# A change to a kernel

A Trainium2 kernel in raw Bass. Each change is traced through the code before it is run; then its result is given, and at the end why.

## The inputs

From the reference program:

~~~python
D_MODEL = 1024
BATCH = 1
SEQ = 1024
DEPTH = 2
N_HEADS = 16
HEAD_DIM = 64
ROPE_THETA = 10000.0
RMS_EPS = 1e-6
NEG_INF = -1e30
BIG = 1e30
NSA_KV_GROUPS = 2
CMP_BLOCK = 32
CMP_STRIDE = 16
CMP_HIDDEN = 256
SEL_BLOCK = 64
SEL_TOP_N = 16
WINDOW = 512
NSA_Q_BLOCK = 32
DSA_KV_RANK = 256
IDX_HEADS = 8
IDX_DIM = 64
DSA_TOP_K_MAX = 256
DSA_Q_BLOCK = 128
D_FF = 2816
CONV_WIDTH = 3
NSA_Q_W = N_HEADS * HEAD_DIM
NSA_KV_W = NSA_KV_GROUPS * HEAD_DIM
NSA_IN_W = NSA_Q_W + 6 * NSA_KV_W + 3 * N_HEADS
DSA_IN_W = N_HEADS * HEAD_DIM + DSA_KV_RANK + IDX_HEADS * IDX_DIM + IDX_DIM + IDX_HEADS
N_NSA = (DEPTH + 1) // 2
N_DSA = DEPTH // 2
kernel_name = "hybrid_nsa_dsa_convffn_trunk"
_drawn_inputs = setup_inputs
def setup_inputs(seed: int = 0) -> dict:
    key = jax.random.key(seed)
    ks = jax.random.split(key, 20)
    dh = HEAD_DIM
    def nrm(k, shape, scale):
        return jax.random.normal(k, shape, dtype=jnp.float32) * scale
    return {
        "x": nrm(ks[0], (BATCH, SEQ, D_MODEL), 1.0),
        "norm_g": 1.0 + nrm(ks[1], (DEPTH, 4, D_MODEL), 0.02),
        "nsa_w_in": nrm(ks[2], (N_NSA, D_MODEL, NSA_IN_W), D_MODEL ** -0.5),
        "nsa_cmp_pe_k": nrm(ks[3], (N_NSA, CMP_BLOCK, dh), 0.1),
        "nsa_cmp_w1_k": nrm(ks[4], (N_NSA, CMP_BLOCK * dh, CMP_HIDDEN), (CMP_BLOCK * dh) ** -0.5),
        "nsa_cmp_w2_k": nrm(ks[5], (N_NSA, CMP_HIDDEN, dh), CMP_HIDDEN ** -0.5),
        "nsa_cmp_pe_v": nrm(ks[6], (N_NSA, CMP_BLOCK, dh), 0.1),
        "nsa_cmp_w1_v": nrm(ks[7], (N_NSA, CMP_BLOCK * dh, CMP_HIDDEN), (CMP_BLOCK * dh) ** -0.5),
        "nsa_cmp_w2_v": nrm(ks[8], (N_NSA, CMP_HIDDEN, dh), CMP_HIDDEN ** -0.5),
        "nsa_w_out": nrm(ks[9], (N_NSA, N_HEADS * dh, D_MODEL), (N_HEADS * dh) ** -0.5),
        "dsa_w_in": nrm(ks[10], (N_DSA, D_MODEL, DSA_IN_W), D_MODEL ** -0.5),
        "dsa_kv_norm": 1.0 + nrm(ks[11], (N_DSA, DSA_KV_RANK), 0.02),
        "dsa_w_uk": nrm(ks[12], (N_DSA, DSA_KV_RANK, dh), DSA_KV_RANK ** -0.5),
        "dsa_w_uv": nrm(ks[13], (N_DSA, DSA_KV_RANK, dh), DSA_KV_RANK ** -0.5),
        "dsa_w_out": nrm(ks[14], (N_DSA, N_HEADS * dh, D_MODEL), (N_HEADS * dh) ** -0.5),
        "ffn_w_up": nrm(ks[15], (DEPTH, D_MODEL, 2 * D_FF), D_MODEL ** -0.5),
        "ffn_conv_w": nrm(ks[16], (DEPTH, CONV_WIDTH, 2 * D_FF), CONV_WIDTH ** -0.5),
        "ffn_conv_b": nrm(ks[17], (DEPTH, 2 * D_FF), 0.02),
        "ffn_w_down": nrm(ks[18], (DEPTH, D_FF, D_MODEL), D_FF ** -0.5),
    }
def setup_inputs(seed=0):
    import zlib
    import numpy as np
    out = dict(_drawn_inputs(seed))
    spreads = {}
    factors = {'nsa_cmp_pe_k': 2.682, 'dsa_kv_norm': 4.97}
    for name, (base, spread) in spreads.items():
        noise = np.random.default_rng([zlib.crc32(name.encode()), seed]).standard_normal(out[name].shape)
        drawn = base * np.exp(spread * noise) if base else spread * noise
        out[name] = __import__('jax').numpy.asarray(drawn.astype(out[name].dtype))
    for name, factor in factors.items():
        out[name] = (out[name] * factor).astype(out[name].dtype)
    return out
~~~

## The kernel

This version passes the check below. Parts that the changes do not touch are left out, as marked.

~~~python
import concourse.bass as bass
from concourse import mybir
from collections import namedtuple
from contextlib import ExitStack
F32 = mybir.dt.float32
F32R = mybir.dt.float32r
BF16 = mybir.dt.bfloat16
I32 = mybir.dt.int32
I16 = mybir.dt.int16
U16 = mybir.dt.uint16
ALU = mybir.AluOpType
ACT = mybir.ActivationFunctionType
AX = mybir.AxisListType
P = 128
T = 1024
D = 1024
DT = D // P
HALF = 512
QT = T // P
NH = 16
DH = 64
# ... lines 22 to 31 left out
class WeightPlan:
# ... lines 33 to 36 left out
        self.last_done = [None, None, None]
# ... lines 38 to 43 left out
        self.last_done[split] = done
        self.n += 1
        return info
    def loop(self, slots, count, free, done):
        period = len(slots)
        infos = []
        for b, (raw, split) in enumerate(slots):
# ... lines 51 to 55 left out
            before = sum(1 for c in same_raw if c <= b)
# ... lines 57 to 59 left out
        for b, (raw, split) in enumerate(slots):
# ... lines 61 to 64 left out
        return infos
# ... lines 66 to 72 stand in the diff
    for kb in range(4 * hf + 4):
        low = max(kb, 4 * hf)
        high = 4 * hf + 3 if kind == "full" else min(kb + 4, 4 * hf + 3)
        diag = kb >= 4 * hf
        far = kind == "near" and high == kb + 4
# ... lines 78 to 99 stand in the diff
        for kind in kinds:
            for h in range(2):
                if kind == "cmp":
                    peaks.append(Peak(r, kind, h, 0, 0))
                else:
                    peaks += [Peak(r, kind, h, ii, c) for ii in range(4)
                              for c in range(1 + order[r][1])]
    return peaks
# ... lines 108 to 132 stand in the diff
        seen, pending = -1, []
# ... lines 134 to 136 left out
        for x, p in enumerate(self.peaks):
            if p.r == 0:
                step = -1
            else:
                us = when[x] if p.r < 3 else max(when[x], self.begin[self.ends[p.r - 3] + 1] + 5.0)
# ... lines 142 to 153 left out
        self.total = {r: sum(p.r <= r for p in self.peaks) for r in range(ROUNDS)}
        cmp_peaks = "cmp" in self.kinds
        self.extra = {r: (2 * (r + 1) if cmp_peaks else 0) + sum(hf for _, hf in self.order[:r + 1])
                      for r in range(ROUNDS)}
# ... lines 158 to 165 stand in the diff
            if (rb + 1) % self.nb == 0:
# ... lines 167 to 169 left out
        for r in range(ROUNDS):
# ... lines 171 to 176 stand in the diff
        if g + 1 < GROUPS:
# ... lines 178 to 180 left out
def trunk(nc, A, out):
    ctx = ExitStack()
    with ctx:
        def semaphore(name):
            return ctx.enter_context(nc.semaphore(name))
# ... lines 186 to 188 left out
        HL = sb("HL", [P, DT, T], F32R)
        WR = sb("WR", [P, 2, T], F32)
        WH = sb("WH", [P, 3, T], F32R)
        WL = sb("WL", [P, 3, T], F32R)
        COLS = sb("COLS", [P, 98], F32)
        IDENT = sb("IDENT", [P, P], F32)
        ONES = sb("ONES", [P, P], F32)
# ... lines 196 to 201 left out
        SQ = [sb("SQ_a", [P, 2, DT, HALF], F32, scope)]
        RT = [sb("RT_a", [P, 2, HALF], F32, scope)]
        ROWS = sb("ROWS", [P, 4, P], F32, scope)
        CONV = sb("CONV", [P, 3, P], F32, scope)
        scope.close()
        N = {}
        scope = ExitStack()
        for name, shape, dt in (
                ("IDB", [P, P], BF16), ("MZ", [P, 5 * P], BF16), ("CMPM", [P, QT, P], BF16),
# ... lines 211 to 217 stand in the diff
        for name, shape, dt in (
# ... lines 219 to 225 left out
            N[name] = sb("n_" + name, shape, dt, inner)
        blocks = ExitStack()
# ... lines 228 to 230 left out
        for name, dt in (("QFQ", F32), ("ROTQ", F32), ("QHQ", F32R), ("QLQ", F32R)):
            N[name] = sb("n_" + name, [P, 2, HALF], dt, queries)
# ... lines 233 to 246 stand in the diff
        FF = []
# ... lines 248 to 266 left out
        M = {}
# ... lines 268 to 274 stand in the diff
        M["WKVF"] = sb("m_WKVF", [P, 2, P], F32, latents)
# ... lines 276 to 285 left out
            M[name] = sb("m_" + name, shape, dt, scope)
# ... lines 287 to 291 left out
            M[name] = sb("m_" + name, shape, dt, inner)
# ... lines 293 to 297 left out
            M[name] = sb("m_" + name, shape, F32R, latents)
        latents.close()
        ranks = ExitStack()
        for name, dt in (("HI", I16), ("LO", U16)):
            M[name] = sb("m_" + name, [P, 33, P], dt, ranks)
# ... lines 303 to 309 stand in the diff
        def bank(b):
            return PS[:, b, :]
# ... lines 312 to 316 left out
        plan = WeightPlan()
# ... lines 318 to 324 left out
        qk = semaphore("a_qk")
        up_mm = semaphore("f_up")
        down_mm = semaphore("f_dn")
        plans = [AttentionPlan(("full", "near", "cmp"), 0.0, [(r // 2, r % 2) for r in range(ROUNDS)]),
                 AttentionPlan(("full",), 0.08, [(r % PAIRS, r // PAIRS) for r in range(ROUNDS)])]
# ... lines 330 to 336 stand in the diff
        L0["kv"] = [plan.one(n % 2, n % 3, (k0_mm, 2 * n + 2)) for n in range(7)]
# ... lines 338 to 346 left out
        F = [ffn_plan(0)]
        L1 = {}
# ... lines 349 to 355 left out
        def load(sp, info, src, shape=None, it=0):
            if info["raw_before"] is not None:
                sp.wait_ge(w_split, at(info["raw_before"], it) + 1)
            dst = WR[:, info["raw"], :]
            if shape:
                dst = dst.rearrange("p (k n) -> p k n", k=shape)
            sp.dma_start(dst, src).then_inc(w_raw[info["raw"]], 16)
        def split(pool, info, it=0, after=False):
            r, s = info["raw"], info["split"]
            if after:
                pool.wait_ge(w_split, info["n"])
            pool.wait_ge(w_raw[r], at(info["landed"], it))
            if info["free"] is not None:
                sem, value, step = (*info["free"], 0)[:3]
                pool.wait_ge(sem, value + step * it if step else value)
            nc.gpsimd.tensor_tensor(TOUCH[:, :], WR[:, r, 0:1], WR[:, r, 0:1], ALU.mult)
            nc.gpsimd.tensor_scalar(WH[:, s, :], WR[:, r, :], 1.0, 0.0, ALU.mult,
                                    ALU.add).then_inc(w_hi, 1)
            pool.wait_ge(w_hi, at(info["n"], it) + 1)
            nc.gpsimd.tensor_tensor(WL[:, s, :], WR[:, r, :], WH[:, s, :].bitcast(F32),
                                    ALU.subtract).then_inc(w_split, 1)
        def high_split_act(act, info):
            r, x = info["raw"], info["split"]
            act.wait_ge(w_raw[r], info["landed"])
            act.wait_ge(*info["free"])
            act.wait_ge(w_hi, info["n"])
            nc.scalar.activation(WH[:, x, :], WR[:, r, :], ACT.Copy).then_inc(w_hi, 1)
        def low_split_dve(dve, info):
            r, x = info["raw"], info["split"]
            dve.wait_ge(w_hi, info["n"] + 1)
            dve.wait_ge(w_split, info["n"])
            nc.vector.tensor_tensor(WL[:, x, :], WR[:, r, :], WH[:, x, :].bitcast(F32),
                                    ALU.subtract).then_inc(w_split, 1)
# ... lines 389 to 396 left out
        def project(dst, info, hf, k0=0, k1=DT):
# ... lines 398 to 550 left out
                last.then_inc(n_sum[hf], 1)
# ... lines 552 to 557 stand in the diff
        a_slot = [semaphore(f"a_slot{x}") for x in range(3)]
        a_chain = [semaphore(f"a_chain{x}") for x in range(3)]
        class Layer:
            def __init__(self, n, B, ns, infos, keys, group):
# ... lines 562 to 565 left out
                before = plans[:n]
                nb = sum(x.nb for x in before)
# ... lines 568 to 579 stand in the diff
                self.hl0 = ROUNDS * n
# ... lines 581 to 586 stand in the diff
                return self.slot0[r % 3] + 80 * (r // 3) + 80
# ... lines 588 to 592 left out
        def rotate_act(dst, src, scale=1.0):
# ... lines 594 to 609 left out
        def query_high(r, h, c0=0, w=HALF):
            return WH[:, r % 3, h * HALF + c0:h * HALF + c0 + w]
        def query_low(r, h, c0=0, w=HALF):
            return WL[:, r % 3, h * HALF + c0:h * HALF + c0 + w]
        def triangle(a):
            return a.B["MZ"][:, 4 * P:5 * P]
        def mask_tile(a, i, kb, count):
            first = i * (i + 1) // 2 + kb
            return a.B["MASK"][:, first:first + count, :].rearrange("p b n -> p (b n)")
# ... lines 619 to 626 left out
        def load_queries_sp(sp, a, r):
            s = r % 3
            k = 2 * a.order[r][0] + a.order[r][1]
# ... lines 630 to 636 stand in the diff
                dst = WH[64 * half:64 * half + 64, s, :].bitcast(F32).rearrange("d (h t) -> d h t", h=2)
                sp.dma_start(dst, high).then_inc(a_slot[s], 16)
            dst = WL[64:128, s, :].bitcast(F32).rearrange("d (h t) -> d h t", h=2)
            sp.dma_start(dst, low).then_inc(a_slot[s], 16)
        def rows_sp(sp, a, r):
            sp.wait_ge(a_me, a.me0 + r + 1)
            n = 4 * a.nb
            for h in range(2):
                sp.dma_start(
                    WL[0:a.nb, r % 3, h * HALF:(h + 1) * HALF].bitcast(F32).rearrange("b (i q) -> b i q", i=4),
                    a.B["MT"][h * n:(h + 1) * n, r % 2, :]).then_inc(a_slot[r % 3], 16)
        def peak_pe(pe, a, y, x):
            p = a.plan.peaks[x]
            if x == 0 or a.plan.peaks[x - 1].r != p.r:
                pe.wait_ge(a_slot[p.r % 3], a.queries_in(p.r))
# ... lines 652 to 663 left out
        def ring_pe(pe, a, step):
            for y in a.plan.ring_at.get(step, ()):
# ... lines 666 to 674 left out
                else:
                    pe.wait_ge(a_md, a.md0 + a.plan.total[x])
# ... lines 677 to 756 stand in the diff
                act.wait_ge(a_slot[(r - 2) % 3], a.rows_in(r - 2))
# ... lines 758 to 777 stand in the diff
            else:
                act.wait_ge(a_tt, a.tt0 + (a.nb - 1) * (r + 1))
# ... lines 780 to 782 left out
        def attention_act(act, a):
            plan = a.plan
            queries_saved(act, a)
            for s in range(-1, plan.steps):
                if s == -1:
# ... lines 788 to 803 stand in the diff
                    output_high_act(act, a, r)
        def peak_dve(dve, a, y, x):
            p = a.plan.peaks[x]
            B, r, nb, hf = a.B, p.r, a.nb, a.order[p.r][1]
# ... lines 808 to 811 left out
            if p.kind == "cmp":
                src = PS[:, 3 + y % 3, 0:4 * DH].rearrange("p (i n) -> p i n", i=4)
                mask = B["CMPM"][:, 4 * hf:4 * hf + 4, 0:DH]
                dst = B["CS"][:, p.h, :].rearrange("p (i n) -> p i n", i=4)
                if r >= 1:
                    dve.wait_ge(a_mc, a.mc0 + a.plan.extra[r - 1])
                nc.vector.tensor_tensor(dst, src, mask, ALU.add).then_inc(a_md, 1)
# ... lines 819 to 861 left out
        def apply_dve(dve, a, rb):
            slot, r, b = rb % a.ns, rb // a.nb, rb % a.nb
            T, TMP = a.B["T"][:, r % 2, :], a.B["TMP"][:, :]
# ... lines 865 to 869 left out
            nc.vector.tensor_tensor(T if b == 0 else TMP, a.B["OP"][:, slot, :], a.B["RB"][:, slot, :],
                                    ALU.mult).then_inc(a_tm, 1)
# ... lines 872 to 878 left out
            nc.vector.tensor_tensor(dst, a.B["T"][:, r % 2, :],
                                    HH[:, m, tokens(hf)].bitcast(F32),
                                    ALU.subtract).then_inc(a_hl, 1)
        def attention_dve(dve, a):
# ... lines 883 to 886 left out
            for s in range(-1, plan.steps):
                for y in plan.ring_at.get(s, ()):
                    what, x = plan.ring[y]
                    if what == "peak":
                        peak_dve(dve, a, y, x)
                        r = plan.peaks[x].r
                        if a.order[r][1] and x + 1 == plan.total[r]:
# ... lines 894 to 899 stand in the diff
                    apply_dve(dve, a, rb)
                for r in plan.low_at.get(s, ()):
                    output_low_dve(dve, a, r)
# ... lines 903 to 908 stand in the diff
                load(sp, a.infos["out"][k], wout(k), DT)
            queries_saved(sp, a)
            for s in range(-1, plan.steps):
                for r in plan.loads_at.get(s, ()):
# ... lines 913 to 925 stand in the diff
                    sp.dma_start(r_save[a.n][rb].rearrange("h (p j) -> p h j", j=4),
                                 a.B["R5"][:, slot, :, :]).then_inc(a_chain[slot], 16)
                for rb in plan.spread_at.get(s, ()):
                    slot = rb % a.ns
                    sp.wait_ge(a_chain[slot], a.chained(rb, 1))
                    for h in range(2):
# ... lines 932 to 939 stand in the diff
                load(sp, a.infos["out"][k], wout(k % DT), DT)
        def outproj_pe(pe, a, n):
            for k in range(2 * DT):
                if k % DT == 0:
# ... lines 944 to 949 stand in the diff
# ... lines 950 to 953 left out
        def outproj_act(act, a, n):
            site = 2 * n + 1
            squares, highs = {2: (0, 3), 3: (3, 6), 4: (6, 8)}, {6: (0, 4), 7: (4, 8)}
            for k in range(2 * DT):
                hf, m = k // DT, k % DT
                act.wait_ge(out_mm, 16 * n + k + 1)
                if k == 0:
                    act.wait_ge(a_hl, a.hl0 + ROUNDS)
# ... lines 962 to 1388 left out
        def prep0_act(act):
# ... lines 1390 to 1395 left out
            for u in range(15):
# ... lines 1397 to 1434 left out
                if u >= 1 and (u - 1) // 2 in VAL_TILES:
                    j, hf = (u - 1) // 2, (u - 1) % 2
                    v = 2 * VAL_TILES[j] + hf
# ... lines 1438 to 1444 stand in the diff
            for half in range(2):
# ... lines 1446 to 1494 left out
        def prep0_dve(dve):
# ... lines 1496 to 1502 left out
            nc.vector.memset(N["VC"][:, :, :], 0.0)
# ... lines 1504 to 1512 stand in the diff
            nc.vector.memset(N["KSB"][0:1, :, :].bitcast(F32), -1.0)
            nc.vector.memset(N["KWB"][0:2, :, :].bitcast(F32), -1.0)
            nc.vector.memset(N["KCB"][0:3, :, DH:2 * DH].bitcast(F32), -1.0).then_inc(S["zero"], 1)
            dve.wait_ge(S["zero"], 2)
            nc.vector.memset(N["KWB"][0:1, :, :].bitcast(F32), 0.0)
            nc.vector.memset(N["KCB"][0:2, :, DH:2 * DH].bitcast(F32), 0.0).then_inc(S["zero"], 1)
            dve.wait_ge(S["zero"], 3)
# ... lines 1520 to 1524 left out
            keys = 0
            for u in range(15):
                if u < 14 and u // 2 in KEY_TILES:
# ... lines 1528 to 1531 left out
                    QF, ROT = N["QF"], N["ROT"]
# ... lines 1533 to 1576 left out
            QF, ROT = (N[x][:, 0:P].rearrange("p (g n) -> p g n", g=2) for x in ("QF", "ROT"))
# ... lines 1578 to 1584 left out
            nc.vector.tensor_tensor(N["KCA"][64:128, :, DH:2 * DH], QF[64:128],
                                    N["KCB"][64:128, :, DH:2 * DH].bitcast(F32),
                                    ALU.subtract).then_inc(a_ready, 1)
            for k in range(ROUNDS + 1):
# ... lines 1589 to 1600 left out
                if k < ROUNDS:
                    dve.wait_ge(a_t1, a.q0 + k + 1)
                    dve.wait_ge(a_t2, a.q0 + k + 1)
                    nc.vector.tensor_tensor(N["QFQ"][:, k % 2, :], N["QFQ"][:, k % 2, :],
                                            N["ROTQ"][:, k % 2, :], ALU.add).then_inc(a_qf, 1)
# ... lines 1606 to 1609 left out
        sem1 = {name: semaphore("k1_" + name) for name in (
            "consts", "wkv", "ev", "rope", "rh", "rl", "vtr", "vdone", "sq", "sum", "root", "cn",
# ... lines 1612 to 1618 stand in the diff
            return M["VT"][:, 0, :] if k % 2 else M["QF"][:, 0:HALF]
# ... lines 1620 to 1773 left out
        def prep1_act(act):
# ... lines 1775 to 1809 left out
                                     ACT.Copy).then_inc(S["rh"], 1)
# ... lines 1811 to 1817 stand in the diff
            for hf in range(2):
# ... lines 1819 to 1887 left out
                    last = nc.scalar.activation(tile_of("MASK", i), tile_of("HI" if bit < 15 else "LO", i),
                                                ACT.Sign, bias=M["CAND"][:, i - 2:i - 1], scale=-1.0,
                                                accum_out=M["CNT"][:, i - 2:i - 1])
# ... lines 1891 to 1911 left out
            nc.scalar.activation(tile_of("MASK", i), tile_of("MASK", i), ACT.Copy,
                                 scale=MASKED).then_inc(sem1["mask"], 1)
# ... lines 1914 to 1927 left out
                    nc.vector.tensor_scalar(tile_of("MASK", i), tile_of(source, i), CAND[:, i - 2:i - 1],
                                            None, ALU.is_lt, ALU.add, accum_out=CNT[:, i - 2:i - 1])
# ... lines 1930 to 1956 left out
            nc.vector.scalar_tensor_tensor(out=tile_of("MASK", i), in0=Z, scalar=thr, in1=equal,
                                           op0=ALU.is_lt, op1=ALU.add).then_inc(sem1["nonsel"], 1)
            dve.wait_ge(sem1["nonsel"], i - 1)
        def prep1_dve(dve):
# ... lines 1961 to 1984 left out
                nc.vector.tensor_tensor(M["KDA"][64:128, 0, tok], QF[0:64, 0:HALF],
                                        M["KDA"][0:64, 0, tok].bitcast(F32),
                                        ALU.subtract).then_inc(S["rl"], 1)
            def accumulate(j, n):
# ... lines 1989 to 1993 left out
                nc.vector.scalar_tensor_tensor(
                    out=tile_of("Z", i), in0=M["R"][:, n % 2, 0:(i + 1) * P],
                    scalar=M["WI"][:, i, 2 * j + h:2 * j + h + 1], in1=tile_of("Z", i), op0=ALU.mult,
                    op1=ALU.add).then_inc(S["acc"], 1)
            dve.wait_ge(saved, 32)
# ... lines 1999 to 2005 stand in the diff
# ... lines 2006 to 2079 left out
                last = nc.vector.tensor_scalar(tile_of("MASK", i), tile_of("Z", i), 0.0, None, ALU.is_ge,
                                               ALU.add, accum_out=CNT[:, i - 2:i - 1])
# ... lines 2082 to 2094 left out
                last = nc.vector.tensor_scalar(tile_of("MASK", i), tile_of("HI", i), M["TA"][:, i - 2:i - 1],
                                               None, ALU.is_gt, ALU.add, accum_out=CNT[:, i - 2:i - 1])
# ... lines 2097 to 2183 left out
        @block.gpsimd
# ... lines 2185 to 2196 stand in the diff
                act.wait_ge(x_tr, n + 1)
# ... lines 2198 to 2329 left out
~~~

## The check

Each version is built for the chip and then run in the instruction-level simulator with its race detector on. The run must end, and the outputs must be finite and agree with the reference within bounds. A version can fail by a data race, a semaphore race, a deadlock, NaN or inf, wrong values, a read of memory that it has not written, or a refusal by the build. The simulator fills memory that was never written with NaN and refuses most reads of bytes that still belong to an earlier tile.

## Change 1, to the kernel above

~~~diff
--- before.py
+++ after.py
@@ -66,7 +66,8 @@
 def at(value, it):
     return value[0] + value[1] * it if isinstance(value, tuple) else value
 ROUNDS = 2 * PAIRS
-Unit = namedtuple("Unit", "r kind h kb c0 w diag far first last g rb")
+PARTS = 6
+Item = namedtuple("Item", "r kind kb c0 w diag far first last rb u px")
 Peak = namedtuple("Peak", "r kind h ii c")
 def key_blocks(hf, kind):
     blocks = []
@@ -78,22 +79,18 @@
         blocks.append((kb, (low - 4 * hf) * P, (high - low + 1) * P, diag, far))
     blocks.sort(key=lambda b: b[2] < HALF)
     return blocks
-def attention_units(kinds, order):
-    units, groups = [], 0
+def attention_items(kinds, order):
+    items = []
     for r in range(ROUNDS):
         for n, kind in enumerate(kinds):
             rb = r * len(kinds) + n
             if kind == "cmp":
-                units.append(Unit(r, kind, 0, 0, 0, HALF, False, False, True, True, groups, rb))
-                groups += 2
+                items.append(Item(r, kind, 0, 0, HALF, False, False, True, True, rb, 0, None))
                 continue
-            for h in range(2):
-                blocks = key_blocks(order[r][1], kind)
-                for x, (kb, c0, w, diag, far) in enumerate(blocks):
-                    units.append(Unit(r, kind, h, kb, c0, w, diag, far, x == 0, x == len(blocks) - 1,
-                                      groups, rb))
-                groups += 1
-    return units
+            blocks = key_blocks(order[r][1], kind)
+            for x, (kb, c0, w, diag, far) in enumerate(blocks):
+                items.append(Item(r, kind, kb, c0, w, diag, far, x == 0, x == len(blocks) - 1, rb, 0, None))
+    return items
 def attention_peaks(kinds, order):
     peaks = []
     for r in range(ROUNDS):
@@ -108,25 +105,50 @@
 class AttentionPlan:
     def __init__(self, kinds, dense, order):
         self.kinds, self.nb, self.order = kinds, len(kinds), order
-        self.units, self.peaks = attention_units(kinds, order), attention_peaks(kinds, order)
-        self.NU = len(self.units)
+        self.items, self.peaks = attention_items(kinds, order), attention_peaks(kinds, order)
+        self.NI = len(self.items)
+        self.closes = {x.rb: s for s, x in enumerate(self.items) if x.last}
+        self.divisor_step = {rb: s + 2 for rb, s in self.closes.items()}
+        self.divisors_at = {}
+        for rb, s in self.divisor_step.items():
+            self.divisors_at.setdefault(s, []).append(rb)
+        self.number()
         self.begin = [0.0]
-        for u in self.units:
-            cost = 3.4 if u.kind == "cmp" else max(0.7, 1.6 * u.w / HALF + dense * u.w / P)
-            self.begin.append(self.begin[-1] + cost)
-        self.opens = {r: min(x for x, u in enumerate(self.units) if u.r == r) for r in range(ROUNDS)}
-        self.ends = {r: max(x for x, u in enumerate(self.units) if u.r == r) for r in range(ROUNDS)}
-        self.closes = {u.rb: x for x, u in enumerate(self.units) if u.last}
+        for s, x in enumerate(self.items):
+            cost = 2.1 if x.kind == "cmp" else max(1.1, 2.2 * x.w / HALF + 2 * dense * x.w / P)
+            self.begin.append(self.begin[-1] + cost + 0.9 * len(self.divisors_at.get(s, ())))
+        self.opens = {r: min(s for s, x in enumerate(self.items) if x.r == r) for r in range(ROUNDS)}
+        self.ends = {r: max(s for s, x in enumerate(self.items) if x.r == r) for r in range(ROUNDS)}
+        self.last_unit = {r: max(x.u + (x.kind != "cmp") for x in self.items if x.r == r) for r in range(ROUNDS)}
         self.place_peaks()
         self.place_chains()
+    def number(self):
+        unit, parts = 0, 0
+        self.divisor_unit = {}
+        for s in range(-1, self.NI + 2):
+            if s + 1 < self.NI:
+                x = self.items[s + 1]
+                paired = x.kind != "cmp"
+                self.items[s + 1] = x._replace(u=unit, px=None if x.first else parts)
+                unit += 1 + paired
+                parts += 0 if x.first else 2
+            for rb in self.divisors_at.get(s, ()):
+                self.divisor_unit[rb] = unit
+                unit += 1
+        self.units, self.parts = unit, parts
+        self.added, total = {}, 0
+        for x in self.items:
+            total += 0 if x.first else 2
+            self.added[x.rb] = total
+        self.part_item = [s for s, x in enumerate(self.items) if not x.first for _ in range(2)]
     def step(self, us):
         if us >= self.begin[-1]:
-            return self.NU + int((us - self.begin[-1]) / 1.5)
+            return self.NI + int((us - self.begin[-1]) / 1.5)
         return max(sum(b <= us for b in self.begin) - 1, 0)
     def place_peaks(self):
         when, t = [0.0] * len(self.peaks), float("inf")
         for x in reversed(range(len(self.peaks))):
-            due = self.begin[max(self.opens[self.peaks[x].r] - 2, 0)] - 7.0
+            due = self.begin[max(self.opens[self.peaks[x].r] - 1, 0)] - 7.0
             t = min(t - 0.85, due)
             when[x] = t
         self.ring, self.ring_at, self.peak_at = [], {}, {}
@@ -158,8 +180,8 @@
     def place_chains(self):
         self.sums_at, self.apply_at, self.low_at, self.spread_at, self.rows_at, self.loads_at = (
             {} for _ in range(6))
-        for rb, x in self.closes.items():
-            t = self.begin[x + 1]
+        for rb, s in self.divisor_step.items():
+            t = self.begin[min(s + 1, self.NI)] + 1.5 * max(s + 1 - self.NI, 0)
             self.sums_at.setdefault(self.step(t + 4.5), []).append(rb)
             self.spread_at.setdefault(self.step(t + 7.0), []).append(rb)
             self.apply_at.setdefault(self.step(t + 11.5), []).append(rb)
@@ -171,6 +193,7 @@
             s = -1 if r < 3 else self.ends[r - 3] - 1
             self.loads_at.setdefault(s, []).append(r)
         self.steps = 1 + max(max(x) for x in (self.sums_at, self.apply_at, self.low_at, self.spread_at))
+        self.weights_at = {self.ends[13] + 2: 0, self.ends[14] + 2: 1, self.ends[15] + 1: 2}
 def ffn_order():
     order = [("up", 0, t) for t in range(4)]
     for g in range(GROUPS):
@@ -211,7 +234,7 @@
                 ("KSA", [P, 2, T], F32R), ("KSB", [P, 2, T], F32R),
                 ("KWA", [P, 2, T], F32R), ("KWB", [P, 2, T], F32R),
                 ("KCA", [P, 2, 3 * DH], F32R), ("KCB", [P, 2, 3 * DH], F32R),
-                ("VS", [P, 2, QT, P], F32), ("VW", [P, 2, QT, P], F32), ("VC", [P, 2, P], F32),
+                ("VS", [P, 2, QT, DH], F32), ("VW", [P, 2, QT, DH], F32), ("VC", [P, 2, P], F32),
                 ("ONB", [P, P], F32), ("G4", [P, 2, 3 * NH, 4], F32)):
             N[name] = sb("n_" + name, shape, dt, scope)
         inner = ExitStack()
@@ -233,14 +256,14 @@
         queries.close()
         inner.close()
         inner = ExitStack()
-        def attention_buffers(B, prefix, ns, nb):
+        def attention_buffers(B, prefix, ns, na):
             for name, shape, dt in (
-                    ("PX", [P, 4, HALF], F32), ("OP", [P, ns, HALF], F32), ("DR", [P, ns, HALF], F32),
+                    ("PX", [P, PARTS, HALF], F32), ("ACC", [P, na, HALF], F32), ("OP", [P, ns, HALF], F32), ("DR", [P, ns, HALF], F32),
                     ("RB", [P, ns, HALF], F32), ("T", [P, 2, HALF], F32), ("TMP", [P, HALF], F32),
                     ("R4", [P, ns, 2, 4], F32), ("R5", [P, ns, 2, 4], F32), ("NM", [P, 2, P], F32),
                     ("MT", [P, 2, P], F32), ("CS", [P, 2, 4 * DH], F32), ("JUNK", [P, 2, HALF], BF16)):
                 B[name] = sb(prefix + name, shape, dt, inner)
-        attention_buffers(N, "n_", 3, 3)
+        attention_buffers(N, "n_", 3, 5)
         inner.close()
         scope.close()
         Y = []
@@ -268,7 +291,7 @@
         scope = ExitStack()
         for name, shape, dt in (
                 ("IDB", [P, P], BF16), ("MZ", [P, 5 * P], BF16),
-                ("KDA", [P, 1, T], F32R), ("KDB", [P, 1, T], F32R), ("V", [P, 1, QT, P], F32)):
+                ("KDA", [P, 1, T], F32R), ("KDB", [P, 1, T], F32R), ("V", [P, 1, QT, DH], F32)):
             M[name] = sb("m_" + name, shape, dt, scope)
         latents = ExitStack()
         M["CH"] = sb("m_CH", [P, 2, T], F32R, latents)
@@ -303,7 +326,7 @@
         ranks.close()
         inner.close()
         inner = ExitStack()
-        attention_buffers(M, "m_", 2, 1)
+        attention_buffers(M, "m_", 2, 4)
         inner.close()
         scope.close()
         PS = ctx.enter_context(nc.psum_tensor("PS", [P, 8, HALF], F32))
@@ -330,7 +353,7 @@
         def attention_weights(n, infos, first):
             infos["q"] = [plan.one((first + m) % 2, (first + m) % 3, (proj, 16 * n + 2 * m + 2))
                           for m in range(PAIRS)]
-            plan.last_done = [(qk, n * plans[0].NU + plans[n].ends[r] + 1) for r in (15, 13, 14)]
+            plan.last_done = [(qk, n * plans[0].units + plans[n].last_unit[r] + 1) for r in (15, 13, 14)]
             infos["out"] = [plan.one((k + 1) % 2, (k + 1) % 3, (out_mm, 16 * n + k + 1))
                             for k in range(2 * DT)]
         L0 = {}
@@ -552,6 +575,7 @@
         a_rot, a_t1, a_t2, a_qf, a_qhi, a_qlo, a_ready, a_pk, a_md, a_mc, a_me, a_ex, a_pv, a_ov = (
             semaphore("a_" + x) for x in ("rot", "t1", "t2", "qf", "qhi", "qlo", "ready", "pk", "md",
                                           "mc", "me", "ex", "pv", "ov"))
+        a_added = semaphore("a_added")
         a_rc, a_rr, a_tm, a_tt, a_hh, a_hl = (
             semaphore("a_" + x) for x in ("rc", "rr", "tm", "tt", "hh", "hl"))
         a_saved = [semaphore(f"a_saved{x}") for x in range(2)]
@@ -568,12 +592,13 @@
                 self.q0 = ROUNDS * n
                 self.saved0 = 32 * PAIRS * n
                 self.ready0 = 5 * n
-                self.qk0 = sum(x.NU for x in before)
+                self.qk0 = sum(x.units for x in before)
+                self.pv0 = sum(x.NI for x in before)
+                self.added0 = sum(x.parts for x in before)
                 self.pk0 = sum(len(x.ring) for x in before)
                 self.md0 = sum(len(x.peaks) for x in before)
                 self.mc0 = sum(x.extra[ROUNDS - 1] for x in before)
                 self.me0 = ROUNDS * n
-                self.ov0 = 2 * ROUNDS * nb
                 self.rb0 = ROUNDS * nb
                 self.rc0 = sum(ROUNDS * x.nb for x in before if x.nb > 1)
                 self.tt0 = sum(ROUNDS * (x.nb - 1) for x in before)
@@ -581,6 +606,14 @@
                 self.slot0 = [80 * n * len(range(x, ROUNDS, 3)) for x in range(3)]
                 self.chain0 = [80 * sum(len(range(x, ROUNDS * p.nb, s)) for p, s in zip(before, (3, 2)))
                                for x in range(3)]
+            def probabilities(self, x, h):
+                if not x.first:
+                    return self.B["PX"][:, (x.px + h) % PARTS, 0:x.w]
+                slot = 2 * (x.rb % self.nb) + h if self.nb > 1 else 2 * (x.rb % 2) + h
+                return self.B["ACC"][:, slot, :]
+            def total(self, rb, h):
+                slot = 2 * (rb % self.nb) + h if self.nb > 1 else 2 * (rb % 2) + h
+                return self.B["ACC"][:, slot, :]
             def queries_in(self, r):
                 return self.slot0[r % 3] + 80 * (r // 3) + 48
             def rows_in(self, r):
@@ -630,7 +663,7 @@
             if r < 3:
                 sp.wait_ge(proj, a.q0 + 2 * PAIRS)
             else:
-                sp.wait_ge(qk, a.qk0 + a.plan.ends[r - 3] + 1)
+                sp.wait_ge(qk, a.qk0 + a.plan.last_unit[r - 3] + 1)
             high = qh_save[k].rearrange("(h d) t -> d h t", h=2)
             low = ql_save[k].rearrange("(h d) t -> d h t", h=2)
             for half in range(2):
@@ -677,80 +710,117 @@
                     pe.wait_ge(a_mc, a.mc0 + a.plan.extra[x])
                     nc.tensor.transpose(PS[:, 3 + y % 3, 0:P], a.B["NM"][:, x % 2, :],
                                         IDENT[:, :]).then_inc(a_pk, 1)
-        def scores_pe(pe, a, u):
-            n = a.plan.units[u]
-            B, g, hf = a.B, a.group(a.order[n.r][0]), a.order[n.r][1]
-            if u == a.plan.opens[n.r]:
-                pe.wait_ge(a_slot[n.r % 3], a.rows_in(n.r))
+        def bank_free(pe, a, u):
             if u >= 3:
                 pe.wait_ge(a_ex, a.qk0 + u - 2)
-            dst = PS[:, u % 3, 0:n.w]
+        def scores_pe(pe, a, s):
+            n = a.plan.items[s]
+            B, g, hf = a.B, a.group(a.order[n.r][0]), a.order[n.r][1]
+            if s == a.plan.opens[n.r]:
+                pe.wait_ge(a_slot[n.r % 3], a.rows_in(n.r))
             if n.kind == "cmp":
+                u = n.u
+                bank_free(pe, a, u)
                 for h in range(2):
                     c = DH * (1 - h)
-                    nc.tensor.matmul(dst, B["KCA"][:, g, c:c + P], query_high(n.r, h),
+                    nc.tensor.matmul(bank(u % 3), B["KCA"][:, g, c:c + P], query_high(n.r, h),
                                      start=h == 0, stop=False)
-                    nc.tensor.matmul(dst, B["KCB"][:, g, c:c + P], query_low(n.r, h),
+                    nc.tensor.matmul(bank(u % 3), B["KCB"][:, g, c:c + P], query_low(n.r, h),
                                      start=False, stop=False)
                 for ii in range(4):
                     last = nc.tensor.matmul(PS[:, u % 3, ii * P:(ii + 1) * P],
                                             B["CMPM"][:, 4 * hf + ii, :], B["IDB"][:, :],
                                             start=False, stop=ii == 3)
-            else:
-                KA, KB = (B[x] for x in a.keys[n.kind][0:2])
-                keys = slice(n.kb * P, (n.kb + 1) * P)
-                masks = []
-                for ii in range(n.c0 // P, (n.c0 + n.w) // P):
-                    i = 4 * hf + ii
-                    if "MASK" in B and i >= 2:
-                        masks.append((ii, mask_tile(a, i, n.kb, 1)))
-                    elif i == n.kb:
-                        masks.append((ii, triangle(a)))
-                    elif n.far and i == n.kb + 4:
-                        masks.append((ii, B["MZ"][:, 0:P]))
-                nc.tensor.matmul(dst, KA[:, g, keys], query_high(n.r, n.h, n.c0, n.w),
+                last.then_inc(qk, 1)
+                return
+            KA, KB = (B[x] for x in a.keys[n.kind][0:2])
+            keys = slice(n.kb * P, (n.kb + 1) * P)
+            masks = []
+            for ii in range(n.c0 // P, (n.c0 + n.w) // P):
+                i = 4 * hf + ii
+                if "MASK" in B and i >= 2:
+                    masks.append((ii, mask_tile(a, i, n.kb, 1)))
+                elif i == n.kb:
+                    masks.append((ii, triangle(a)))
+                elif n.far and i == n.kb + 4:
+                    masks.append((ii, B["MZ"][:, 0:P]))
+            for h in range(2):
+                u = n.u + h
+                bank_free(pe, a, u)
+                dst = PS[:, u % 3, 0:n.w]
+                nc.tensor.matmul(dst, KA[:, g, keys], query_high(n.r, h, n.c0, n.w),
                                  start=True, stop=False)
-                last = nc.tensor.matmul(dst, KB[:, g, keys], query_low(n.r, n.h, n.c0, n.w),
+                last = nc.tensor.matmul(dst, KB[:, g, keys], query_low(n.r, h, n.c0, n.w),
                                         start=False, stop=not masks)
                 for x, (ii, mask) in enumerate(masks):
                     o = ii * P - n.c0
                     last = nc.tensor.matmul(PS[:, u % 3, o:o + P], mask, B["IDB"][:, :],
                                             start=False, stop=x == len(masks) - 1)
+                last.then_inc(qk, 1)
+        def values_pe(pe, a, s):
+            n = a.plan.items[s]
+            B, g = a.B, a.group(a.order[n.r][0])
+            b = 6 + n.rb % 2
+            if n.first and n.rb >= 2:
+                pe.wait_ge(a_ov, a.rb0 + n.rb - 1)
+            if n.kind == "cmp":
+                pe.wait_ge(a_ex, a.qk0 + n.u + 1)
+                nc.tensor.matmul(bank(b), B["VC"][:, g, :], a.probabilities(n, 0), start=True,
+                                 stop=True).then_inc(a_pv, 1)
+                return
+            pe.wait_ge(a_ex, a.qk0 + n.u + 2)
+            V = B[a.keys[n.kind][2]]
+            for h in range(2):
+                last = nc.tensor.matmul(PS[64 * h:64 * h + 64, b, n.c0:n.c0 + n.w], V[:, g, n.kb, :],
+                                        a.probabilities(n, h), start=n.first, stop=n.last)
+            last.then_inc(a_pv, 1)
+        def divisors_pe(pe, a, rb):
+            u = a.plan.divisor_unit[rb]
+            bank_free(pe, a, u)
+            if a.plan.kinds[rb % a.nb] == "cmp":
+                nc.tensor.matmul(bank(u % 3), a.B["ONB"][:, :], a.total(rb, 0), start=True,
+                                 stop=True).then_inc(qk, 1)
+                return
+            pe.wait_ge(a_added, a.added0 + a.plan.added[rb])
+            for h in range(2):
+                last = nc.tensor.matmul(PS[64 * h:64 * h + 64, u % 3, :], ONES[:, 0:DH], a.total(rb, h),
+                                        start=True, stop=True)
             last.then_inc(qk, 1)
-        def values_pe(pe, a, u):
-            n = a.plan.units[u]
-            B, g = a.B, a.group(a.order[n.r][0])
-            pe.wait_ge(a_ex, a.qk0 + u + 1)
-            probs = B["PX"][:, u % 4, 0:n.w]
-            if n.kind == "cmp":
-                if n.g:
-                    pe.wait_ge(a_ov, a.ov0 + n.g)
-                nc.tensor.matmul(bank(6), B["VC"][:, g, :], probs, start=True, stop=True)
-                last = nc.tensor.matmul(bank(7), B["ONB"][:, :], probs, start=True, stop=True)
-            else:
-                if n.first and n.g >= 2:
-                    pe.wait_ge(a_ov, a.ov0 + n.g - 1)
-                V = B[a.keys[n.kind][2]]
-                last = nc.tensor.matmul(PS[:, 6 + n.g % 2, n.c0:n.c0 + n.w], V[:, g, n.kb, :], probs,
-                                        start=n.first, stop=n.last)
-            last.then_inc(a_pv, 1)
         def attention_pe(pe, a):
             pe.wait_ge(a_ready, a.ready0 + 5)
+            plan = a.plan
             ring_pe(pe, a, -1)
-            for u in range(2):
-                scores_pe(pe, a, u)
-            for s in range(a.plan.NU):
-                if s + 2 < a.plan.NU:
-                    scores_pe(pe, a, s + 2)
+            scores_pe(pe, a, 0)
+            for s in range(plan.NI + 2):
+                if s + 1 < plan.NI:
+                    scores_pe(pe, a, s + 1)
                 ring_pe(pe, a, s)
-                values_pe(pe, a, s)
-        def exp_act(act, a, u):
-            n = a.plan.units[u]
-            act.wait_ge(qk, a.qk0 + u + 1)
-            if u >= 4:
-                act.wait_ge(a_pv, a.qk0 + u - 3)
-            nc.scalar.activation(a.B["PX"][:, u % 4, 0:n.w], PS[:, u % 3, 0:n.w],
-                                 ACT.Exp).then_inc(a_ex, 1)
+                if s < plan.NI:
+                    values_pe(pe, a, s)
+                for rb in plan.divisors_at.get(s, ()):
+                    divisors_pe(pe, a, rb)
+        def exp_act(act, a, s):
+            n = a.plan.items[s]
+            for h in range(1 if n.kind == "cmp" else 2):
+                if not n.first and n.px + h >= PARTS:
+                    act.wait_ge(a_pv, a.pv0 + a.plan.part_item[n.px + h - PARTS] + 1)
+                    act.wait_ge(a_added, a.added0 + n.px + h - PARTS + 1)
+                act.wait_ge(qk, a.qk0 + n.u + h + 1)
+                nc.scalar.activation(a.probabilities(n, h), PS[:, (n.u + h) % 3, 0:n.w],
+                                     ACT.Exp).then_inc(a_ex, 1)
+        def add_pool(pool, a, s):
+            n = a.plan.items[s]
+            if n.first:
+                return
+            if a.plan.items[s - 1].first:
+                pool.wait_ge(a_pv, a.pv0 + s)
+            for h in range(2):
+                x = n.px + h
+                pool.wait_ge(a_ex, a.qk0 + n.u + h + 1)
+                if x >= 2:
+                    pool.wait_ge(a_added, a.added0 + x - 1)
+                total = a.total(n.rb, h)[:, n.c0:n.c0 + n.w]
+                nc.gpsimd.tensor_tensor(total, total, a.probabilities(n, h), ALU.add).then_inc(a_added, 1)
         def rows_act(act, a, y, r):
             act.wait_ge(a_pk, a.pk0 + y + 1)
             if r >= 2:
@@ -758,20 +828,16 @@
             n = 8 * a.nb
             nc.scalar.activation(a.B["MT"][0:n, r % 2, :], PS[0:n, 3 + y % 3, 0:P],
                                  ACT.Copy).then_inc(a_me, 1)
-        def evict_act(act, a, u):
-            n = a.plan.units[u]
-            slot = n.rb % a.ns
-            act.wait_ge(a_pv, a.qk0 + u + 1)
-            if n.h == 0 and n.rb >= a.ns:
-                act.wait_ge(a_tm, a.rb0 + n.rb - a.ns + 1)
-            OP, DR = a.B["OP"], a.B["DR"]
-            if n.kind == "cmp":
-                nc.scalar.activation(OP[:, slot, :], bank(6), ACT.Copy)
-                nc.scalar.activation(DR[:, slot, :], bank(7), ACT.Copy).then_inc(a_ov, 2)
-            else:
-                b, o = 6 + n.g % 2, 64 * n.h
-                nc.scalar.activation(DR[o:o + 1, slot, :], PS[64:65, b, :], ACT.Copy)
-                nc.scalar.activation(OP[o:o + 64, slot, :], PS[0:64, b, :], ACT.Copy).then_inc(a_ov, 1)
+        def evict_act(act, a, rb):
+            slot = rb % a.ns
+            act.wait_ge(a_pv, a.pv0 + a.plan.closes[rb] + 1)
+            if rb >= a.ns:
+                act.wait_ge(a_tm, a.rb0 + rb - a.ns + 1)
+            nc.scalar.activation(a.B["OP"][:, slot, :], bank(6 + rb % 2), ACT.Copy).then_inc(a_ov, 1)
+        def divisors_act(act, a, rb):
+            u = a.plan.divisor_unit[rb]
+            act.wait_ge(qk, a.qk0 + u + 1)
+            nc.scalar.activation(a.B["DR"][:, rb % a.ns, :], bank(u % 3), ACT.Copy).then_inc(a_ex, 1)
         def output_high_act(act, a, r):
             if a.nb == 1:
                 act.wait_ge(a_tm, a.rb0 + r + 1)
@@ -788,16 +854,19 @@
                     for y in plan.ring_at[-1]:
                         if plan.ring[y][0] == "rows":
                             rows_act(act, a, y, plan.ring[y][1])
-                    for u in range(2):
-                        exp_act(act, a, u)
+                    exp_act(act, a, 0)
                     continue
-                if s + 2 < plan.NU:
-                    exp_act(act, a, s + 2)
+                if s + 1 < plan.NI:
+                    exp_act(act, a, s + 1)
                 for y in plan.ring_at.get(s, ()):
                     if plan.ring[y][0] == "rows":
                         rows_act(act, a, y, plan.ring[y][1])
-                if s < plan.NU and plan.units[s].last:
-                    evict_act(act, a, s)
+                if s < plan.NI and plan.items[s].last:
+                    evict_act(act, a, plan.items[s].rb)
+                for rb in plan.divisors_at.get(s, ()):
+                    divisors_act(act, a, rb)
+                if s in plan.weights_at:
+                    high_split_act(act, a.infos["out"][plan.weights_at[s]])
                 if a.n == 1 and s in LATE_MASKS:
                     mask_act(act, LATE_MASKS[s])
                 for r in plan.low_at.get(s, ()):
@@ -894,6 +963,8 @@
                             join_peaks_dve(dve, a, r)
                 if a.n == 1 and s in LATE_MASKS:
                     mask_dve(dve, LATE_MASKS[s])
+                if s in plan.weights_at:
+                    low_split_dve(dve, a.infos["out"][plan.weights_at[s]])
                 for rb in plan.sums_at.get(s, ()):
                     sums_dve(dve, a, rb)
                 for rb in plan.apply_at.get(s, ()):
@@ -903,6 +974,8 @@
         def attention_pool(pool, a):
             pool.wait_ge(proj, a.q0 + 2 * PAIRS)
             nc.gpsimd.memset(WL[0:64, :, :].bitcast(F32), 0.0).then_inc(a_ready, 1)
+            for s in range(a.plan.NI):
+                add_pool(pool, a, s)
         def attention_sp(sp, a, wout, layer_no):
             plan = a.plan
             for k in range(2):
@@ -913,13 +986,15 @@
                     load_queries_sp(sp, a, r)
                 for r in plan.rows_at.get(s, ()):
                     rows_sp(sp, a, r)
-                if 0 <= s < plan.NU and s == plan.closes[plan.units[s].rb]:
-                    rb = plan.units[s].rb
+                for rb in plan.divisors_at.get(s, ()):
                     slot = rb % a.ns
-                    sp.wait_ge(a_ov, a.ov0 + 2 * (rb + 1))
+                    sp.wait_ge(a_ex, a.qk0 + plan.divisor_unit[rb] + 1)
                     for h in range(2):
                         sp.dma_start(a.B["R4"][:, slot, h, :],
                                      a.B["DR"][64 * h:64 * h + 1, slot, :]).then_inc(a_chain[slot], 16)
+                if plan.weights_at.get(s - 2) in (0, 1):
+                    k = 2 + plan.weights_at[s - 2]
+                    load(sp, a.infos["out"][k], wout(k), DT)
                 for rb in plan.sums_at.get(s, ()):
                     slot = rb % a.ns
                     sp.wait_ge(a_rr, a.rb0 + rb + 1)
@@ -932,8 +1007,6 @@
                         sp.dma_start(a.B["RB"][64 * h:64 * h + 64, slot, :],
                                      r_save[a.n][rb, h:h + 1, :].broadcast_to([64, HALF])
                                      ).then_inc(a_chain[slot], 16)
-            for k in range(2, 4):
-                load(sp, a.infos["out"][k], wout(k), DT)
             sp.wait_ge(a_hl, a.hl0 + ROUNDS)
             sp.dma_start(XT[layer_no + 1][:, :, :], x_save).then_inc(restored, 16)
             for k in range(4, 2 * DT):
@@ -944,6 +1017,8 @@
                     pe.wait_ge(a_hl, a.hl0 + (a.first_half if k == 0 else ROUNDS))
                 pe.wait_ge(w_split, a.infos["out"][k]["n"] + 1)
                 pe.wait_ge(out_ev, 16 * n + k + 1)
+                if k == 0:
+                    pe.wait_ge(a_ex, a.qk0 + a.plan.units)
                 project(bank(k % 4), a.infos["out"][k], k // DT).then_inc(out_mm, 1)
                 if k == DT:
                     stat_pe(pe, 2 * n + 1, "post", 0)
@@ -1438,7 +1513,7 @@
                     act.wait_ge(S["vtr"], v + 1)
                     blocks = bank(4 + v % 2)
                     V = N["VS"] if j == 3 else N["VW"]
-                    nc.scalar.activation(V[:, :, 4 * hf:4 * hf + 4, 0:DH],
+                    nc.scalar.activation(V[:, :, 4 * hf:4 * hf + 4, :],
                                          blocks.rearrange("p (b g d) -> p g b d", b=4, g=2),
                                          ACT.Copy).then_inc(S["gex"], 1)
             act.wait_ge(S["w2"], 32)
@@ -1504,9 +1579,7 @@
             nc.vector.memset(N["KCA"][:, :, :].bitcast(F32), 0.0)
             nc.vector.memset(N["KCB"][:, :, :].bitcast(F32), 0.0)
             nc.vector.memset(N["KSB"][0:64, :, :].bitcast(F32), 0.0)
-            nc.vector.memset(N["KWB"][0:64, :, :].bitcast(F32), 0.0)
-            nc.vector.memset(N["VS"][:, :, :, DH:P], 1.0)
-            nc.vector.memset(N["VW"][:, :, :, DH:P], 1.0).then_inc(S["zero"], 1)
+            nc.vector.memset(N["KWB"][0:64, :, :].bitcast(F32), 0.0).then_inc(S["zero"], 1)
             dve.wait_ge(S["zero"], 1)
             nc.vector.memset(N["ONB"][0:64, 0:64], 1.0)
             nc.vector.memset(N["ONB"][64:128, 64:128], 1.0)
@@ -1612,7 +1685,7 @@
             "wh", "wl", "ch", "cl", "kv", "chain", "rot", "t1", "sc", "rel",
             "acc", "cand", "sgn", "signed", "nonsel", "mask", "turn0", "turn1")}
         LATENT_UNITS = [(0, 0), (1, 0), (2, 0), (0, 1), (1, 1), (2, 1), (3, 0), (3, 1)]
-        LATE_MASKS = {3: 4, 14: 5, 25: 6, 36: 7}
+        LATE_MASKS = {2: 4, 7: 5, 13: 6, 19: 7}
         ACT_TILES = (6, 7)
         DVE_TILES = (2, 3, 4, 5)
         def query_value(k):
@@ -1811,7 +1884,7 @@
             def values(hf):
                 act.wait_ge(S["vtr"], 3 + hf)
                 nc.scalar.activation(
-                    M["V"][:, 0, 4 * hf:4 * hf + 4, 0:DH],
+                    M["V"][:, 0, 4 * hf:4 * hf + 4, :],
                     bank(4 + hf).rearrange("p (b n) -> p b n", b=4)[:, :, 64:128],
                     ACT.Copy).then_inc(S["cn"], 1)
             act.wait_ge(saved, 32)
@@ -1999,7 +2072,6 @@
             for hf in range(2):
                 normalized(dve, hf, 2)
             nc.vector.memset(M["MZ"][:, 0:4 * P], 0.0)
-            nc.vector.memset(M["V"][:, :, :, DH:P], 1.0)
             nc.vector.memset(M["Z"][:, :, :], 0.0)
             link1(dve, nc.vector.memset(M["KDB"][0:64, :, :].bitcast(F32), 0.0))
             nc.vector.memset(M["KDB"][0:1, :, :].bitcast(F32), -1.0)
@@ -2185,12 +2257,8 @@
         def _(pool):
             prep0["pool"](pool)
             attention_pool(pool, A0)
-            for x in L0["out"][0:3]:
-                split(pool, x)
             prep1["pool"](pool)
             attention_pool(pool, A1)
-            for x in L1["out"][0:3]:
-                split(pool, x)
         @block.scalar
         def _(act):
             for n in range(1, 16, 2):
~~~

### Trace

1. Hunks in order.
   - Plan: `Unit` becomes `Item`. One full or near item owns two units (h=0,1), a cmp item one, and each rb adds a divisor unit at step close+2.
   - `begin`, peak due times and chain times change, and `weights_at` is new.
   - VS, VW and V shrink to DH columns. PX has 6 slots. ACC is new (5 slots in layer 0, 4 in layer 1).
   - `last_done` uses `last_unit`. `a_added`, `pv0` and `added0` are new, and `ov0` goes.
   - PE: bank u%3 for scores and divisors, bank 6+rb%2 for values. ACT: exp, evict, divisor copy. Pool: adds.
   - Out weights 0..2 are split by ACT and DVE inside attention, and loads 2 and 3 move into the SP loop.
   - outproj has one more wait. The ones memsets go. LATE_MASKS becomes {2,7,13,19}. The Pool splits are removed.

2. Numbering against issue order. `number()` gives item s+1 its units, then the divisors at s. PE does `scores_pe(0)`, then per s: scores s+1, values s, divisors at s. ACT does exp s+1, then `divisors_act`. The largest divisor step is NI-1+2 = NI+1, inside `range(plan.NI + 2)`. `a_ex` rises once per unit in that order, so `a_ex >= qk0+u-2` means unit u-3 has left bank u%3. The counts agree.

3. Can ACC be overwritten early? `exp_act` on a first item waits only on `qk`. Layer 0: full closes at c, its divisor is at PE step c+2, near (at least 4 items) and cmp follow, and the next full opens at c+6 or later, scored at step c+5. Layer 1, two slots per parity: rb+2 opens at c+5, scored at c+4, after c+2. The Trainium skill's TensorE page says matmuls complete in program order, so that `qk` covers the divisor's read, and the divisor had waited for `a_added`. Cmp uses slot 4 of 5, with a longer distance. Closed.

4. Are first blocks full width? Full kb=0 has w=512. Near hf=0 kb=0 has 512. Near hf=1 kb=0 has 128, but the sort puts `w < HALF` last, so kb=3 leads. The whole ACC slot is written before any add.

5. Pool adds. The item after a first waits `a_pv >= pv0+s`, so values of the first item have read ACC. Each add waits for exp through `a_ex`, and for part x-2 through `a_added >= added0+x-1`, the same half's previous add. All operands are F32 in SBUF, legal for Pool. PX part 6 (slot 0) waits for PE on `part_item[0]` and for `a_added >= 1`, so both readers are covered. A later part follows the same formula.

6. PSUM values. h=0 writes partitions 0:64 and h=1 writes 64:128 of bank 6+rb%2, each with `start=n.first`. The Trainium skill's PSUM page says a first matmul clears bits by bank and the quadrants it writes, so h=1 does not clear h=0. The bank is reused after `a_ov >= rb0+rb-1`, which is the eviction of rb-2, now one increment per rb. The divisor pair follows the same split. M=64 outputs start at 0 or 64, which is legal.

7. Who writes the divisor inputs? ONES is an existing F32 [P,P] constant, and its fill is in left-out lines. The cmp divisor uses ONB and ACC slot 4, whose exp the cmp values already awaited. DR gets the whole bank, and rows 0 and 64 feed R4. For cmp, ONB's two blocks give each head's sum. SP waits on `a_ex` at the divisor unit. OP was evicted two steps earlier on ACT's FIFO, so apply, after the chain, is behind it.

8. OP and DR reuse. `evict_act` waits `a_tm` for rb-ns, and `divisors_act` comes later on ACT. Could this deadlock with `apply_at`? Layer 1: t=begin[6]=13.36, +11.5=24.86, and begin[12]=24.27, so apply of rb 0 is DVE step 12 while ACT evicts rb 2 at step 11. PE scores item 13 at step 12 and needs only exp of item 12, which ACT issued at step 11 before the evict. DVE can therefore reach 12. Eight steps on, evict of rb 4 at 19 needs apply at 20. `mask_dve(7)` at 19 stands before it; the visible tail waits on DVE's own `nonsel`, and the rest is left out.

9. Do the splits cross that dependency? Layer 0, near r13 closing at c: ends[13]=c+1, ends[14]=c+10. The cmp evict at c+10 needs cmp r13's apply: t=begin[c+4], items c+4..c+10 cost 10.35 plus one divisor 0.9 = 11.25, below 11.5, so apply is at DVE step c+11. `low_split_dve` is at c+12, after it. It clears by one step. The split at c+3 meets only older evicts.

10. Split slots. out[0] writes slot 1 after r13, out[1] slot 2 after r14, out[2] slot 0 after r15, matching `last_done` (15,13,14). `last_unit` includes h=1. The high split waits raw, `free` and `w_hi`; the low split waits `w_hi` n+1 and `w_split` n. SP loads k=2 at ends[13]+4, after the split of out[0] at ends[13]+2, and k=3 at ends[14]+4 after out[1]. ACT needs k=2 at ends[15]+1. No cycle. Pool's later splits were already behind splits 3..15 done elsewhere.

11. Tail. outproj starts on bank 0. Divisor units used banks 0..2, and the new wait `a_ex >= qk0+units` frees them all. Layer 1's `pv0`, `added0`, `qk0` and `rb0` sum NI, parts, units and 48; each counter has those increments.

12. Space, layer 0. HH (its line is left out, taken as 32 KiB like HL) with HL, WR, WH and WL is 96 KiB; constants about 1.4; key, value and mask scope 49.5; attention 12+10+6+6+6+4+2+6.2 = 52.2. About 199 of 208 KiB, net growth 6. Small left-out buffers remain, and a refusal is not indicated. Layer 1 is smaller here, though where Z and `equal` lie relative to the larger overlay is left out.

13. Rows for r=1, layer 1. Item 4 is scored at PE step 3 before `ring_pe(3)`, so its rows must be in the ring by step 2. Its peaks fall at step 0 (begin[3]-7 is about -0.9 for layer 1, since 2.84+2.13+1.42 = 6.39 is below 7 by 0.6). The lag of the rows entry is in left-out lines. A small lag fits and nothing printed shows more.

14. V tiles. Memsets of columns DH:P go with the columns. `S["zero"]` still gets its one increment, on the KWB memset. `V[:, g, n.kb, :]` is [128,64], fully written by the ACT copies.

15. Weighing. No printed line gives a certain fault. The riskiest new access is the ACC rewrite by `exp_act`, closed by PE order and the `qk` wait. What remains is ring timing and overlay lines not printed. The forecast is a pass.

Verdict before the run: it passes the check (chance of passing: 73 in 100).

### Result

The version passed the check. It also gave the right result on a Trainium2 chip.

## Why change 1 passed

A near version failed with a data race:

~~~text
PsumBankConflict: PSUM bank conflict (core 0): Activation READ(PS) and the earlier PE WRITE(PS) both use PSUM bank 0, partitions 0-31, and nothing orders them: the earlier instruction is PE instruction #3253 and engine Activation is only synchronized with PE instructions through #3248.
Prior Instruction I-21950 :  PE Matmult out=[dt.float32@PS_set:[[4096, 128], [1, 512]]] in=[dt.float32r@HL_set+1024:[[8192, 128], [1, 512]], dt.float32r@WH_set+1152:[[3072, 128], [1, 128]]] start_tensor_calc=False stop_tensor_calc=False tile_size=(128, 128) tile_position=(0, 0) 
[cut]
~~~

From that version to this one:

~~~diff
--- before.py
+++ after.py
@@ -1018,4 +1018,6 @@
                 pe.wait_ge(w_split, a.infos["out"][k]["n"] + 1)
                 pe.wait_ge(out_ev, 16 * n + k + 1)
+                if k == 0:
+                    pe.wait_ge(a_ex, a.qk0 + a.plan.units)
                 project(bank(k % 4), a.infos["out"][k], k // DT).then_inc(out_mm, 1)
                 if k == DT:
~~~

The easiest place to break is the hand-over of PSUM bank 0. In attention, bank `u % 3` holds scores and now divisors. In each layer the last unit is a divisor: layer 0 has 448 units and layer 1 has 208, so units 447 and 207 both lie in bank 0. ACT empties it in `divisors_act`. PE then goes to `outproj_pe`, whose first `project(bank(k % 4), ...)` also writes bank 0.

At k=0 the older waits cover the first half of `a_hl`, the split weights and `out_ev`. None is shown to follow the last divisor copy. The added `pe.wait_ge(a_ex, a.qk0 + a.plan.units)` counts one increment per unit, that copy included, and so orders it.

The near version lacks only this wait. Its message has a PE matmul on WH_set+1152, the second k-tile of slot 1, where `infos["out"][0]` lives, writing bank 0, and an Activation read nothing orders. The reader's line is cut, but the added wait on `a_ex` alone removes the fault, and `bank_free` for the last unit had already waited for the bank's previous reader, which leaves `divisors_act` of the last unit. The layer is not printed either.

The deciding rule is the message's: accesses by two engines to one bank and partition range need an order. The Trainium skill's PSUM page says the same by bank × quadrant, and that the chip raises an error rather than stalling. The near version on a chip: not run.

The trace in hindsight. The forecast was right. Step 11 decided it: outproj starts on bank 0, and the wait on `a_ex` for all units frees the three banks. Step 15 ranked the ACC rewrite as riskiest instead.

Step 13 is false in "about -0.9 for layer 1": begin[3] is 6.39, and 6.39 - 7 is -0.61.

Steps 8, 12 and 13 rested partly on left-out lines: `mask_dve(7)` before the apply at step 20, the small buffers and layer 1 overlays, and the lag of the rows entry. The pass shows no deadlock and no refusal from them. The counts in steps 3, 8 and 9 recompute as written.

To carry over. When a change lets one more kind of result use rotating PSUM banks, find the bank of the last unit and check that the next phase's first write there waits for the engine that reads it, not merely for the data that phase consumes.
